# A change to a kernel

A Trainium2 kernel in raw Bass. Each change is traced through the code before it is run; then its result is given, and at the end why.

## The inputs

From the reference program:

~~~python
D_MODEL = 1024
BATCH = 1
SEQ = 256
DEPTH = 2
N_DENSE = (DEPTH + 1) // 2
N_MOE = DEPTH // 2
MLA_HEADS = 8
MLA_NOPE = 64
MLA_ROPE = 32
MLA_QK = MLA_NOPE + MLA_ROPE
MLA_V = 64
MLA_Q_RANK = D_MODEL // 4
MLA_KV_RANK = D_MODEL // 4
ROPE_BASE = 10000.0
Q_BLOCK = 128
GLA_HEADS = 4
GLA_DK = 64
GLA_DV = 128
GLA_GATE_RANK = 16
GLA_TAU = 16.0
GLA_CHUNK = 16
POOL_WINDOWS = (2, 4, 8, 16)
POOL_GROUP = 128
POOL_WIDTH = 4 * POOL_GROUP
N_BRANCH = 3
BRANCH_WIDTH = 512
D_FF = 2816
N_EXPERTS = 8
TOP_K = 2
D_EXPERT = 1408
EPS = 1e-6
IN_SPLITS = (MLA_Q_RANK, MLA_KV_RANK, MLA_ROPE,
             GLA_HEADS * GLA_DK, GLA_HEADS * GLA_DK, GLA_HEADS * GLA_DV, GLA_GATE_RANK, GLA_HEADS * GLA_DV,
             POOL_WIDTH, N_BRANCH * D_MODEL)
D_IN = sum(IN_SPLITS)
kernel_name = 'hybrid_mla_gla_pool_gated_moe'
_drawn_inputs = setup_inputs
def setup_inputs(seed: int = 0) -> dict:
    key = jax.random.key(seed)
    ks = jax.random.split(key, 32)
    f32 = jnp.float32
    def w(k, shape, fan_in):
        return jax.random.normal(k, shape, f32) * fan_in ** -0.5
    def gain(k, shape):
        return 1.0 + 0.05 * jax.random.normal(k, shape, f32)
    x = jax.random.normal(ks[0], (BATCH, SEQ, D_MODEL), f32)
    offset = jax.random.randint(ks[1], (BATCH, 1), 0, 1024, dtype=jnp.int32)
    positions = jnp.arange(SEQ, dtype=jnp.int32)[None, :] + offset
    return {
        'x': x,
        'positions': positions,
        'g_mix': gain(ks[2], (DEPTH, D_MODEL)),
        'w_in': w(ks[3], (DEPTH, D_MODEL, D_IN), D_MODEL),
        'g_cq': gain(ks[4], (DEPTH, MLA_Q_RANK)),
        'w_uq': w(ks[5], (DEPTH, MLA_Q_RANK, MLA_HEADS * MLA_QK), MLA_Q_RANK),
        'g_ckv': gain(ks[6], (DEPTH, MLA_KV_RANK)),
        'w_ukv': w(ks[7], (DEPTH, MLA_KV_RANK, MLA_HEADS * (MLA_NOPE + MLA_V)), MLA_KV_RANK),
        'g_qk_q': gain(ks[8], (DEPTH, MLA_QK)),
        'g_qk_k': gain(ks[9], (DEPTH, MLA_QK)),
        'w_gla_gate_up': w(ks[10], (DEPTH, GLA_GATE_RANK, GLA_HEADS * GLA_DK), GLA_GATE_RANK),
        'b_gla_gate': 0.1 * jax.random.normal(ks[11], (DEPTH, GLA_HEADS * GLA_DK), f32),
        'g_gla_out': gain(ks[12], (DEPTH, GLA_DV)),
        'w_pool': w(ks[13], (DEPTH, len(POOL_WINDOWS), POOL_GROUP, POOL_GROUP), POOL_GROUP),
        'pool_scale': gain(ks[14], (DEPTH, POOL_WIDTH)),
        'w_branch': w(ks[15], (DEPTH, N_BRANCH, BRANCH_WIDTH, D_MODEL), BRANCH_WIDTH),
        'w_out': w(ks[16], (DEPTH, D_MODEL, D_MODEL), D_MODEL),
        'g_ffn': gain(ks[17], (DEPTH, D_MODEL)),
        'w_ffn_gate': w(ks[18], (N_DENSE, D_MODEL, D_FF), D_MODEL),
        'w_ffn_up': w(ks[19], (N_DENSE, D_MODEL, D_FF), D_MODEL),
        'w_ffn_down': w(ks[20], (N_DENSE, D_FF, D_MODEL), D_FF),
        'w_router': w(ks[21], (N_MOE, D_MODEL, N_EXPERTS), D_MODEL),
        'w_exp_gate': w(ks[22], (N_MOE, N_EXPERTS, D_MODEL, D_EXPERT), D_MODEL),
        'w_exp_up': w(ks[23], (N_MOE, N_EXPERTS, D_MODEL, D_EXPERT), D_MODEL),
        'w_exp_down': w(ks[24], (N_MOE, N_EXPERTS, D_EXPERT, D_MODEL), D_EXPERT),
    }
def setup_inputs(seed=0):
    import zlib
    import numpy as np
    out = dict(_drawn_inputs(seed))
    spreads = {}
    factors = {'g_cq': 3.548, 'g_ckv': 2.795, 'g_qk_q': 4.46, 'g_qk_k': 4.525}
    for name, (base, spread) in spreads.items():
        noise = np.random.default_rng([zlib.crc32(name.encode()), seed]).standard_normal(out[name].shape)
        drawn = base * np.exp(spread * noise) if base else spread * noise
        out[name] = __import__('jax').numpy.asarray(drawn.astype(out[name].dtype))
    for name, factor in factors.items():
        out[name] = (out[name] * factor).astype(out[name].dtype)
    return out
~~~

## The kernel

This version passes the check below. Parts that the changes do not touch are left out, as marked.

~~~python
import concourse.bass as bass
from concourse import mybir
from contextlib import ExitStack
import numpy as np
D, T, DEPTH, P = 1024, 256, 2, 128
KD = D // P
TT = T // P
H, NOPE, ROPE, DV = 8, 64, 32, 64
QK = NOPE + ROPE
HALF = ROPE // 2
RANK = D // 4
KR = RANK // P
# ... lines 13 to 16 left out
NG = len(WINDOWS)
# ... lines 18 to 41 left out
HALF_OF = {f"{c}{g}": 2 * UNIT_LOADS.index(f"{c}{g}") for c in "GUD" for g in range(len(GROUPS))}
# ... lines 43 to 46 left out
RW = 4
BATCHES = [(0, 2), (2, 3), (5, 3)]
BATCH_IN = {1: 1, 3: 2}
BATCH_AFTER = {j: k for k, j in enumerate((7, 8, 9, 10, 13, 14, 15, 16))}
# ... lines 51 to 57 stand in the diff
    what = list(EXPERT_AFTER.get(j, ()))
    if e == 0 and j == INFO_AFTER:
        what.append(("info", 0))
    if e in BATCH_IN and j in BATCH_AFTER:
# ... lines 62 to 72 left out
def place_aux():
# ... lines 74 to 77 left out
    for e in range(NE):
        for j in range(HALVES):
            for what, x in expert_after(e, j):
                if what == "info":
                    take(("info", 0), 0)
                elif what == "tr":
# ... lines 84 to 90 left out
    bank, n = AUX[key]
# ... lines 92 to 95 left out
PIECES = 4
# ... lines 97 to 108 left out
W_IN = {"va": (C_GV, 256), "vb": (C_GV + 256, 272), "cq": (C_Q, 256), "ckv": (C_KV, 288), "gq": (C_GQ, 256), "gk": (C_GK, 256),
# ... lines 110 to 117 left out
HALF_K = {"oga": 0, "ogb": 1}
PIECE_WORDS = {x: KD // (2 if x in HALF_K else 1) // PIECES * W_IN[x][1] if x in W_IN else 512 for x in SPLIT}
OPEN = ["oga"] + [f"g{i}" for i in range(0, 12, 2)] + ["out0", "out1"]
USED = [PIECES if x in OPEN else PIECES - 1 for x in SPLIT]
# ... lines 122 to 126 left out
def half_place(j):
    i = j // 2
    half = 0 if UNIT_LOADS[i][0] == "D" else j % 2
    same = [x for x in range(i % NSLOT, len(UNIT_LOADS), NSLOT) if half == 0 or UNIT_LOADS[x][0] != "D"]
    return half, len(same), same.index(i)
NB = 6
QUADS = [f"{a}{hf}" for a in range(TT) for hf in range(2)]
MIX_USES = (["hm00", "hm01", "va", "hm10", "hm11", "vb0", "vb1", "cq", "ckv0", "ckv1", "gq", "lt0", "lt1", "lr", "gk"]
# ... lines 135 to 138 left out
            + [f"v{v}c{c}" for v in (0, 1) for c in range(2)] + ["o3"]
            + [f"v{v}c{c}" for v in range(2, LEVELS + 1) for c in range(2)] + ["go0", "go1"]
            + [f"b0{hf}{a}" for hf in range(2) for a in range(2)] + ["b200", "b201", "yt0", "yt1", "b210", "b211"]
            + ["b100", "b101", "b110", "b111", "mt00", "mt01", "w00", "w01", "mt10", "mt11", "w10", "w11",
# ... lines 143 to 148 stand in the diff
        b, turn = turn, (turn + 1) % NB
        where[(L, name)] = (b, count[b])
        count[b] += 1
# ... lines 152 to 154 left out
USE, MIX_END = place_uses()
def hybrid_trunk(nc, A, out):
# ... lines 157 to 159 left out
    ADD, SUB, MUL, MAX, MIN = ALU.add, ALU.subtract, ALU.mult, ALU.max, ALU.min
    ctx = ExitStack()
    with ctx:
# ... lines 163 to 168 left out
        def sem(name):
            if name not in sems:
                sems[name] = ctx.enter_context(nc.semaphore(name))
            return sems[name]
        ring = sb("ring", [P, NSLOT, SLOT])
        x_tok = sb("x_tok", [P, TT, D])
        hT, = over(("hT", [P, KD, T], F32))
# ... lines 176 to 213 left out
        _, yA_hi, yA_lo = over(("scr_low", [P, 2048], F32), ("yA_hi", [P, KB, T], F32R), ("yA_lo", [P, KB, T], F32R))
# ... lines 215 to 220 left out
        mg_hi, mg_lo = over(("mg_hi", [P, KD, T], F32R), ("mg_lo", [P, KD, T], F32R))
        _, yB_hi, yB_lo = over(("qk_low", [P, 2048], F32), ("yB_hi", [P, KB, T], F32R), ("yB_lo", [P, KB, T], F32R))
        y_parts = {0: (yA_hi, yA_lo), 2: (yB_hi, yB_lo), 1: (yA_hi, yA_lo)}
        psel, _, pall = over(("psel", [P, TT, NE, CAP], F32R), ("qk_mid", [P, 512], F32), ("pall", [P, TT, NE, CAP], F32R))
# ... lines 225 to 237 left out
        ident = sb("ident", [P, P])
# ... lines 239 to 282 left out
        _, rt8, rf8, msel, wt, pos = (us[:, P + i * TT * NE:P + (i + 1) * TT * NE].rearrange("p (a e) -> p a e", a=TT)
                                       for i in range(6))
# ... lines 285 to 305 left out
        def use(L, name):
            b, n = USE[(L, name)]
            return PS[:, b, :], sem(f"bank_full{b}"), sem(f"bank_free{b}"), n
# ... lines 309 to 354 left out
        def rest_lo(dve, u, j):
# ... lines 356 to 358 left out
            hi, lo = split_parts(u, j)
            dve.tensor_tensor(lo, ring[:, (j // 2) % NSLOT, w0:w0 + words], hi.bitcast(F32), SUB).then_inc(sem(f"lo_ready{b}"), 1)
        def rest_half(dve, u, j, part):
# ... lines 362 to 365 left out
            hi, lo = (x[:, part * n:(part + 1) * n] for x in split_parts(u, j))
# ... lines 367 to 377 left out
        def piece_done(eng, L, name, p):
# ... lines 379 to 383 left out
            if p < PIECES - 1 or last in OPEN:
                eng.wait_ge(sem("piece_used"), sum(USED) * before + sum(USED[:y]) + p + 1)
# ... lines 386 to 390 left out
        def piece_no(L, name, p):
            return PIECES * (len(SPLIT) * L + SPLIT_NO[name]) + p
        def piece_of(L, name, p):
            n = PIECE_WORDS[name]
            s, _ = slot_of(L, name)
            return ring[:, s, p * n:(p + 1) * n], m_hi[:, p, 0:n], m_lo[:, p, 0:n]
        block = ctx.enter_context(nc.Block())
        @block.sync
        def _(sp):
            x_rows = A["x"].rearrange("b (a p) d -> p (b a) d", p=P)
            sp.dma_start(x_tok[:, 0, :], x_rows[:, 0, :]).then_inc(sem("x_in0"), 16)
# ... lines 402 to 404 left out
            def mixer_read(L, name):
                if name in SPLIT:
                    sp.wait_ge(sem("m_lo_ready"), piece_no(L, name, PIECES - 1) + 1)
# ... lines 408 to 412 left out
            def mixer_load(L, name):
                s, _ = slot_of(L, name)
                i = LOADS.index(name)
                if i == NSLOT - 1 and L == 0:
                    sp.wait_ge(use(-1, "par")[1], 1)
# ... lines 418 to 421 left out
                def put(src, cols, first=0):
                    kk = src.shape[0] // P
                    dst = ring[:, s, first:first + kk * cols].rearrange("p (k c) -> p k c", k=kk)
                    sp.dma_start(dst, kp(src)).then_inc(sem(f"slot_full{s}"), 16)
                if name == "va" and L == 0:
                    c0, cn = W_IN[name]
# ... lines 428 to 431 left out
                elif name in HALF_K:
                    c0, cn = W_IN[name]
                    kh = HALF_K[name]
                    put(w_in[L, kh * 512:(kh + 1) * 512, c0:c0 + cn], cn)
                elif name in W_IN:
                    c0, cn = W_IN[name]
# ... lines 438 to 442 left out
                elif name == "pool":
                    dst = ring[:, s, 0:NG * P].rearrange("p (g c) -> p g c", g=NG)
                    sp.dma_start(dst, A["w_pool"][L].rearrange("g p c -> p g c")).then_inc(sem(f"slot_full{s}"), 16)
# ... lines 446 to 448 left out
                elif name in GATE_LOADS:
                    j, kh = divmod(int(name[1:]), 2)
                    put(w_in[L, kh * 512:(kh + 1) * 512, C_G + j * 512:C_G + (j + 1) * 512], 512)
                else:
                    kh, c = divmod(int(name[3]), 2)
                    put(A["w_out"][L, kh * 512:(kh + 1) * 512, c * 512:(c + 1) * 512], 512)
            def unit_loads(kind, wg, wu, wd, x, uo):
                wg, wu, wd = wg[x], wu[x], wd[x]
                for i, name in enumerate(UNIT_LOADS):
# ... lines 458 to 466 left out
                    for half in range(2):
                        dst = ring[:, s, half * words:(half + 1) * words]
                        if name[0] == "D":
                            if half:
                                src = wd[g0 * P:(g0 + gn) * P, :].rearrange("(k p) c -> p k c", p=P)
                                dst = ring[:, s, 0:gn * D].rearrange("p (k c) -> p k c", k=gn)
                                sp.dma_start(dst, src).then_inc(sem(f"half_full{s}0"), 16)
                        else:
# ... lines 475 to 477 left out
                            sp.dma_start(dst.rearrange("p (k c) -> p k c", k=KD // 2), src).then_inc(sem(f"half_full{s}{half}"), 16)
            for i, name in enumerate(LOADS):
                mixer_load(0, name)
                if i == 0:
                    sp.dma_start(x_tok[:, 1, :], x_rows[:, 1, :]).then_inc(sem("x_in1"), 16)
# ... lines 483 to 509 left out
        def _(pe):
            def begin(L, name):
                bank, full, free, n = use(L, name)
                if n >= 1:
                    pe.wait_ge(free, n)
                return bank, full
# ... lines 516 to 521 left out
            def evacuated(L, name):
                _, _, free, n = use(L, name)
                pe.wait_ge(free, n + 1)
            def turn_h(L, which, a, c):
                w = 2 * L + (which == "hf")
                bank, full = begin(L, f"{which}{a}{c}")
                if w == 2 * DEPTH - 1:
                    evacuated(L, f"w{c}{a}")
                    rows = x_tok
                else:
                    pe.wait_ge(sem("xn_ready"), norm_block(w, a, c) + 1)
                    rows = xn
                for i in range(4):
                    mm = pe.transpose(bank[:, i * P:(i + 1) * P], rows[:, a, (4 * c + i) * P:(4 * c + i + 1) * P], ident[:, :])
                mm.then_inc(full, 1)
# ... lines 537 to 541 left out
            def used_piece(mm, L, name, p, full=None):
                if p < PIECES - 1 or name in OPEN:
                    mm.then_inc(sem("piece_used"), 1)
                else:
                    mm.then_inc(full, 1)
            def by_pieces(L, name, groups, x_hi=h_hi, x_lo=h_lo, k0=0, total=KD, ahead={}, opening={}):
                cols = W_IN[name][1] if name in W_IN else 512
                per = PIECE_WORDS[name] // cols
                for p in range(PIECES):
                    if p in ahead:
                        ahead[p]()
                    pe.wait_ge(sem("m_lo_ready"), piece_no(L, name, p) + 1)
                    _, hi, lo = piece_of(L, name, p)
                    hi, lo = (x.rearrange("p (k c) -> p k c", c=cols) for x in (hi, lo))
                    for g, (full, dsts) in enumerate(groups):
                        if p == 0 and g in opening:
                            opening[g]()
                        for x, (dst, c0, m, a) in enumerate(dsts):
                            for k in range(per):
                                kt = k0 + p * per + k
                                w = slice(c0, c0 + m)
                                t = slice(0, T) if a is None else slice(a * P, (a + 1) * P)
                                whi, wlo, xhi, xlo = hi[:, k, w], lo[:, k, w], x_hi[:, kt, t], x_lo[:, kt, t]
                                for y, (ww, xx) in enumerate(((whi, xhi), (whi, xlo), (wlo, xhi))):
                                    l, r = (ww, xx) if a is None else (xx, ww)
                                    mm = pe.matmul(dst, l, r, start=(kt == 0 and x == 0 and y == 0),
                                                   stop=(kt == total - 1 and y == 2), skip_group_check=True)
                        if p == PIECES - 1 and name not in OPEN and g < len(groups) - 1:
                            mm.then_inc(full, 1)
                    used_piece(mm, L, name, p, full)
            def token_after_token(L, name, dsts, fulls, x_hi=h_hi, x_lo=h_lo, k0=0, total=KD, between={}, source=None):
                cols = W_IN[name][1] if name in W_IN else 512
                per = PIECE_WORDS[name] // cols
                for a in range(TT):
                    for p in range(PIECES):
                        for ahead in between.get((a, p), ()):
                            ahead()
                        if a == 0:
                            pe.wait_ge(sem("m_lo_ready"), piece_no(L, name, p) + 1)
                        _, hi, lo = piece_of(L, name, p)
                        hi, lo = (x.rearrange("p (k c) -> p k c", c=cols) for x in (hi, lo))
                        for k in range(per):
                            kt = k0 + p * per + k
                            if source and kt % 4 == 0:
                                evacuated(L, f"{source}{a}{kt // 4}")
                            t = slice(a * P, (a + 1) * P)
                            for y, (xx, ww) in enumerate(((x_hi, hi), (x_lo, hi), (x_hi, lo))):
                                mm = pe.matmul(dsts[a], xx[:, kt, t], ww[:, k, :],
                                               start=(kt == 0 and y == 0 and (a == 0 or fulls[0] is not None)),
                                               stop=(kt == total - 1 and y == 2), skip_group_check=True)
                        if a == TT - 1:
                            used_piece(mm, L, name, p, fulls[a])
                    if a == 0 and fulls[0] is not None:
                        mm.then_inc(fulls[0], 1)
# ... lines 596 to 601 left out
            def zeros(n, b):
                for _ in range(n):
                    pe.matmul(PS[:, b, :], zb[:, :], zb[:, :].unsqueeze(1).broadcast_to([P, 4, P]), start=True, stop=True,
                              skip_group_check=True)
# ... lines 606 to 609 left out
            def parameters():
                pe.wait_ge(sem("params_in"), 16 * len(PARAMS))
                bank, full = begin(-1, "par")
                pe.transpose(bank[:, 0:NPAR], ring[0:NPAR, NSLOT - 1, 0:P], ident[0:NPAR, 0:NPAR]).then_inc(full, 1)
            def mixer(L):
# ... lines 615 to 618 left out
                token_after_token(L, "va", [bank[:, a * 256:(a + 1) * 256] for a in range(TT)], [None, full],
                                  between={(0, 2 if L else 3): [lambda: turn_h(L, "hm", 1, 0)], (1, 0): [lambda: turn_h(L, "hm", 1, 1)]}, source="hm")
                if L == 0:
                    parameters()
                groups = []
# ... lines 624 to 629 left out
                groups = []
# ... lines 631 to 665 left out
                for kh in range(2):
                    by_pieces(L, f"og{'ab'[kh]}", [(full, [(bank, 0, 512, a)]) for a, (bank, full) in enumerate(out_gates)],
                              k0=kh * KD // 2)
# ... lines 669 to 687 left out
                def gate(i, ahead={}):
                    groups = []
                    if i == 0:
                        pe.wait_ge(sem("rnb_set"), 2 * L + 1)
                    for a in range(TT):
                        groups.append((sem(f"gate_full{a}"), [(PS[:, 6 + a, :], 0, 512, a)]))
# ... lines 694 to 803 left out
                def branch(n, hf, ahead={}):
                    groups = []
                    for a in range(TT):
                        bank, full = begin(L, f"b{n}{hf}{a}")
                        groups.append((full, [(bank, 0, 512, a)]))
                    pe.wait_ge(sem("y_lo_ready"), (NBR + 1) * L + {0: 1, 2: 2, 1: 4}[n])
                    by_pieces(L, f"br{n}{hf}", groups, *y_parts[n], total=KB, ahead=ahead)
                def turn_merged(hf, tokens=range(TT)):
                    for a in tokens:
                        bank, full = begin(L, f"mt{hf}{a}")
                        pe.wait_ge(sem("merged"), 4 * L + 2 * hf + a + 1)
                        for i in range(4):
# ... lines 816 to 831 stand in the diff
                branch(2, 0)
                turn_y()
                branch(2, 1)
                branch(1, 0)
                branch(1, 1, {2: lambda: turn_merged(0)})
                w0 = [begin(L, f"w0{a}") for a in range(TT)]
                evacuated(L, "mt00"), evacuated(L, "mt01")
# ... lines 839 to 845 stand in the diff
                    turn_h(L, "hf", 0, 1)
            def mixer_left(L, b):
                pe.wait_ge(sem(f"bank_free{b}"), MIX_END[L][b])
            def used(mm, u, j):
                mm.then_inc(sem(f"split_used{half_buffer(u, j)[0]}"), 1)
            def parts(u, j):
                wait_hi(pe, u, j)
                wait_lo(pe, u, j)
                hi, lo = split_parts(u, j)
                if UNIT_LOADS[j // 2][0] != "D":
                    hi, lo = (x.rearrange("p (k c) -> p k c", k=KD // 2) for x in (hi, lo))
                return hi, lo
            def dense(u, first=False):
                def three(dst, whi, wlo, xhi, xlo, start, stop):
                    pe.matmul(dst, whi, xhi, start=start, stop=False, skip_group_check=True)
                    pe.matmul(dst, whi, xlo, start=False, stop=False, skip_group_check=True)
                    return pe.matmul(dst, wlo, xhi, start=False, stop=stop, skip_group_check=True)
                def down(a, j, hi, lo):
                    g0, gn = GROUPS[int(UNIT_LOADS[j // 2][1])]
                    tok = slice(a * P, (a + 1) * P)
                    for x in range(gn):
                        t, c = divmod((j % 2) * gn + x, 2)
                        w = slice(x * 512, (x + 1) * 512)
                        mm = three(PS[:, 4 + 2 * a + c, :], hid_hi[:, g0 + t, tok], hid_lo[:, g0 + t, tok],
                                   hi[:, w], lo[:, w], False, False)
                    return mm
                for j in range(HALVES):
# ... lines 873 to 878 left out
                    hi, lo = parts(dense_unit(u), j)
# ... lines 880 to 893 left out
                    else:
                        up = name[0] == "U"
                        for t in range(g0, g0 + gn):
# ... lines 897 to 901 left out
                            for k in range(KD // 2):
                                kt = (j % 2) * KD // 2 + k
                                if first and j < 2 and t == g0 and k == 0:
                                    evacuated(0, f"hf0{j}"), evacuated(0, f"hf1{j}")
                                c = slice((t - g0) * P, (t - g0 + 1) * P)
                                mm = three(PS[:, tile_bank(t), up * T:(up + 1) * T], hi[:, k, c], lo[:, k, c],
                                           h_hi[:, kt, :], h_lo[:, kt, :], kt == 0, kt == KD - 1)
                            if up and j % 2 == 1 and t < g0 + gn - 1:
                                mm.then_inc(sem("tile_full"), 1)
                            if first and j == 0 and t == g0:
                                turn_h(0, "hf", 1, 1)
# ... lines 913 to 915 left out
                if not first:
                    for a in range(TT):
                        for j in range(HALVES - NSPLIT, HALVES):
                            if a == 1 and j == HALVES - 1:
                                turn_h(1, "hm", 0, 0), turn_h(1, "hm", 0, 1)
                            mm = down(a, j, *parts(dense_unit(u), j))
                            if a == 1:
# ... lines 923 to 938 stand in the diff
                dense(i)
# ... lines 940 to 955 stand in the diff
                e0, ne = BATCHES[0]
                n = ne * CAP
                for part, rows in enumerate((htok_hi, htok_lo)):
                    done = sem(("htok_hi_ready", "htok_lo_ready")[part])
                    for a in tokens:
                        pe.wait_ge(done, a + 1 if pair < KD // 4 else TT + a + 1)
                        for i in range(2):
                            t = 2 * pair + i
                            mm = pe.matmul(PS[:, 2 * pair + part, i * n:(i + 1) * n], rows[:, a, t * P:(t + 1) * P],
                                           psel[:, a, e0:e0 + ne, :], start=(a == 0 and i == 0), stop=(a == TT - 1),
                                           skip_group_check=True)
                    if a == TT - 1:
                        mm.then_inc(sem(("first_hi_full", "first_lo_full")[part]), 1)
            def first_gathered(r, pairs):
                pe.wait_ge(sem("first_hi_copied"), KD // 2 * r + pairs)
                pe.wait_ge(sem("first_lo_copied"), KD // 2 * r + pairs)
# ... lines 972 to 975 left out
            pe.matmul(rank_of[1], tri, msel[:, 1, :], start=False, stop=True, skip_group_check=True).then_inc(sem("rank_full"), 1)
            zeros(LEAD_ZEROS[2], LAST_BANK)
            def gather(r, batch, k):
                e0, ne = BATCHES[batch]
                for part, rows in enumerate((htok_hi, htok_lo)):
# ... lines 981 to 1017 left out
            def expert(r, e, n):
# ... lines 1019 to 1046 left out
                for j in range(HALVES):
# ... lines 1048 to 1050 left out
                    hi, lo = parts(expert_unit(n), j)
# ... lines 1052 to 1108 left out
        def _(pool):
# ... lines 1110 to 1142 left out
            for L in range(DEPTH):
# ... lines 1144 to 1168 left out
                for g, w in enumerate(WINDOWS):
# ... lines 1170 to 1173 left out
                _, f, _, n = use(L, "pt7")
# ... lines 1175 to 1178 left out
            _, f, _, n = use(DEPTH - 1, "pl1")
# ... lines 1180 to 1182 left out
                               channel_multiplier=-1).then_inc(sem("tri_ready"), 1)
            y = out.rearrange("b (a p) d -> p (b a) d", p=P)
            for a in range(TT):
                for c in range(2):
                    _, _, free, n = use(DEPTH - 1, f"w{c}{a}")
                    pool.wait_ge(free, n + 1)
                pool.dma_start(y[:, a, :], x_tok[:, a, :]).then_inc(sem("residual_out"), 16)
            pool.wait_ge(sem("residual_out"), 16 * TT)
            def rows_added(r):
                pool.wait_ge(sem("rows_known"), r + 1)
                for e in range(NE):
                    n = r * NE + e
                    pool.wait_ge(sem("first_ready"), n + 1)
# ... lines 1196 to 1217 left out
        def _(act):
            rows = ring[:, NSLOT - 1, 0:P]
            act.dma_start(gain, A["g_mix"][0:1, :].broadcast_to([P, D])).then_inc(sem("gain_in"), 16)
# ... lines 1221 to 1228 left out
            def full(L, name):
                bank, f, free, n = use(L, name)
                act.wait_ge(f, n + 1)
                return bank, free
            def freed(L, name):
                _, _, free, n = use(L, name)
                act.wait_ge(free, n + 1)
# ... lines 1236 to 1239 left out
            def split(L, name, pieces=range(PIECES)):
                s, r = slot_of(L, name)
                if (L, name) == (0, "va") and max(pieces) < PIECES // 2:
# ... lines 1243 to 1245 left out
                for p in pieces:
                    piece_done(act, L, name, p)
                    raw, hi, _ = piece_of(L, name, p)
                    act.activation(hi, raw, ACT.Copy).then_inc(sem("m_hi_ready"), 1)
            FIRST, LAST = range(PIECES - 1), [PIECES - 1]
            def load_gain(w):
                act.dma_start(gain, A[("g_mix", "g_ffn")[w % 2]][w // 2:w // 2 + 1, :].broadcast_to([P, D])).then_inc(sem("gain_in"), 16)
            def squared(w, a):
# ... lines 1254 to 1257 left out
                act.activation(squares, x_tok[:, a, :], ACT.Square, accum_out=ssn[:, a:a + 1]).then_inc(sem("squared"), 1)
            def roots(w):
                act.wait_ge(sem("squared"), 2 * w + 2)
                act.activation(inv_rms(w), ssn[:, :], ACT.Sqrt, bias=eps[:, 0:1], scale=1.0 / D).then_inc(sem("rn_ready"), 1)
            def high(w, a, c):
# ... lines 1263 to 1269 stand in the diff
            def token_high(a, c):
                d = slice(c * 512, (c + 1) * 512)
                act.wait_ge(sem("xn_ready"), norm_block(2 * DEPTH - 1, a, c) + 1)
                act.activation(htok_hi[:, a, d], xn[:, a, d], ACT.Copy).then_inc(sem("htok_hi_ready"), 1)
            def spread(w):
                act.wait_ge(sem("rnb_full"), w + 1)
                act.activation(rnb[:, :], PS[:, 6, 0:T], ACT.Copy).then_inc(sem("rnb_set"), 1)
            def mixer(L):
# ... lines 1278 to 1285 left out
                if L == 0:
                    bank, free = full(-1, "par")
                    act.activation(par[:, :], bank[:, 0:NPAR], ACT.Copy).then_inc(free, 1)
                    freed(-1, "par")
                    c = PCOL["g_qk_q"]
                    act.activation(par[NOPE:QK, c:c + 2 * DEPTH], ones[NOPE:QK, 0:2 * DEPTH], ACT.Copy).then_inc(sem("gains_ready"), 1)
# ... lines 1292 to 1309 left out
                for a in range(TT):
# ... lines 1311 to 1313 left out
                    act.activation(krt[:, 0, a, :], bank[:, RANK:RANK + ROPE], ACT.Copy, scale=inv_rms(w, a)).then_inc(sem("kr_in"), 1)
                act.wait_ge(sem("latent_inverse"), L + 1)
                for a in range(TT):
                    bank, free = full(L, f"ckv{a}")
                    act.activation(latn[:, a, RANK:2 * RANK], bank[:, 0:RANK], ACT.Copy, scale=rl[:, 2 + a:3 + a]).then_inc(free, 1)
# ... lines 1319 to 1363 left out
                for x in QUADS:
                    a, hf = int(x[0]), int(x[1])
                    bank, free = full(L, f"tq{x}")
                    act.activation(q[:, 4 * hf:4 * hf + 4, a * P:(a + 1) * P], bank[0:QK, :].rearrange("p (h t) -> p h t", h=4),
                                   ACT.Copy, scale=pcol("g_qk_q", L, QK)).then_inc(free, 1)
# ... lines 1369 to 1427 left out
                def turned(h):
# ... lines 1429 to 1432 left out
                    act.activation(PT[:, h % 2, :], bank[:, 0:3 * P], ACT.Copy).then_inc(free, 1)
                def values(i):
                    bank, free = full(L, f"o{i}")
                    act.activation(ys[:, i, :], bank[:, 0:T], ACT.Copy).then_inc(free, 1)
# ... lines 1437 to 1468 left out
                split(L, "out3", FIRST)
                high(w + 1, 0, 0), high(w + 1, 1, 0)
                split(L, "out3", LAST)
                if L == DEPTH - 1:
                    token_high(0, 0), token_high(1, 0)
                for j in range(2):
                    round_hi(act, (L, 0), j, L, 0)
# ... lines 1476 to 1481 stand in the diff
                round_hi(act, (L, 0), 2, L, 0)
                if L < DEPTH - 1:
                    load_gain(w + 2)
# ... lines 1485 to 1487 left out
            def dense(u, first=False):
                def gate_up(g):
# ... lines 1490 to 1494 left out
                    act.activation(hid_hi[:, g0:g0 + gn, :], hidf[:, 0:gn, :], ACT.Copy).then_inc(sem("hid_hi_ready"), 1)
                for j in range(HALVES):
                    for _, g in DENSE_AFTER.get(j - NSPLIT, ()):
# ... lines 1498 to 1515 left out
            def first_tokens(r, pair):
                e0, ne = BATCHES[0]
                act.wait_ge(sem("first_hi_full"), KD // 2 * r + pair + 1)
# ... lines 1519 to 1521 left out
            def rows_out(r, e, n):
# ... lines 1523 to 1532 left out
                act.activation(ye[0:CAP, e % 2, 0:512], PS[0:CAP, 6, :], ACT.Copy, scale=rw[0:CAP, e:e + 1]).then_inc(sem("first_ready"), 1)
            def expert(r, e, n):
                for j in range(HALVES + 1):
                    if j == ESPLIT - 1 and e > 0:
                        rows_out(r, e - 1, n - 1)
                    for what, g in high_after(e, j - ESPLIT):
# ... lines 1539 to 1548 left out
                        elif what == "tr":
# ... lines 1550 to 1552 left out
                            act.activation(hdT_hi[:, g0:g0 + gn, :], PS[:, 4 + b, 0:gn * CAP].rearrange("p (k c) -> p k c", k=gn),
                                           ACT.Copy).then_inc(sem("hdT_hi_ready"), 1)
# ... lines 1555 to 1558 left out
            def one_pass(r):
# ... lines 1560 to 1562 left out
                if isinstance(r, int):
# ... lines 1564 to 1567 left out
                    act.wait_ge(sem("rn_set"), 2 * DEPTH)
                    act.activation(rsp[:, :, 0], inv_rms(2 * DEPTH - 1), ACT.Copy).then_inc(sem("rsp_ready"), 1)
# ... lines 1570 to 1582 left out
        def _(dve):
            step = Chain(dve, sem("dve_step"))
            def full(L, name):
                bank, f, free, n = use(L, name)
                dve.wait_ge(f, n + 1)
                return bank, free
            def freed(L, name):
                _, _, free, n = use(L, name)
                dve.wait_ge(free, n + 1)
# ... lines 1592 to 1630 left out
            def rope_factors():
                dve.wait_ge(sem("rope_tables"), 1)
                dve.wait_ge(sem("grope_in"), 16 * 2 * DEPTH)
# ... lines 1634 to 1661 left out
            def gained(w, a, c):
# ... lines 1663 to 1666 left out
                dve.tensor_tensor(xn[:, a, d], x_tok[:, a, d], gain[:, d], MUL).then_inc(sem("xn_ready"), 1)
# ... lines 1668 to 1691 left out
            def split(L, name, pieces=range(PIECES)):
                for p in pieces:
                    dve.wait_ge(sem("m_hi_ready"), piece_no(L, name, p) + 1)
                    raw, hi, lo = piece_of(L, name, p)
                    dve.tensor_tensor(lo, raw, hi.bitcast(F32), SUB).then_inc(sem("m_lo_ready"), 1)
            FIRST, LAST = range(PIECES - 1), [PIECES - 1]
            def mixer(L):
# ... lines 1699 to 1881 left out
                def y_low(n):
                    i = (0, 2).index(n)
                    dve.wait_ge(sem("y_hi_ready"), 2 * L + i + 1)
                    hi, lo = y_parts[n]
# ... lines 1886 to 1930 left out
                def yt_low(a):
                    bank, free = full(L, f"yt{a}")
                    hi, lo = (y[:, :, a * P:(a + 1) * P] for y in y_parts[1])
                    dve.wait_ge(sem("yt_hi_ready"), 2 * L + a + 1)
                    dve.scalar_tensor_tensor(lo, bank.rearrange("p (h t) -> p h t", t=P), pcol("g_gla_out", L),
                                             hi.bitcast(F32), MUL, SUB).then_inc(free, 1)
                    freed(L, f"yt{a}")
                    dve.engine_nop().then_inc(sem("y_lo_ready"), 1)
                def gated(n, m):
# ... lines 1940 to 1942 left out
                    dst = merged[:, a, hf * 512:(hf + 1) * 512] if n == 0 else g
                    dve.scalar_tensor_tensor(dst, g, 1.0, bank, ADD, MUL).then_inc(free, 1)
                def merge(n, m):
                    hf, a = divmod(m, 2)
                    g = gates[:, 2 * n + hf, a, :]
                    dst = merged[:, a, hf * 512:(hf + 1) * 512]
                    freed(L, f"b{n}{hf}{a}")
                    ins = dve.tensor_tensor(dst, dst, g, ADD)
# ... lines 1951 to 1954 left out
                def merged_low(m):
                    hf, a = divmod(m, 2)
                    bank, free = full(L, f"mt{hf}{a}")
                    y = (slice(None), slice(4 * hf, 4 * hf + 4), slice(a * P, (a + 1) * P))
                    dve.wait_ge(sem("mg_hi_ready"), 4 * L + m + 1)
                    dve.tensor_tensor(mg_lo[y], bank.rearrange("p (k t) -> p k t", t=P), mg_hi[y].bitcast(F32), SUB).then_inc(free, 1)
# ... lines 1961 to 1967 left out
                yt_low(0), yt_low(1)
                split(L, "br10", [0]), merge(2, 0), split(L, "br10", [1]), merge(2, 1), split(L, "br10", [2, 3])
                gated(2, 2), split(L, "br11", [0]), gated(2, 3), split(L, "br11", [1]), merge(2, 2)
# ... lines 1971 to 1976 stand in the diff
                    dve.scalar_tensor_tensor(x, bank, 0.5, x, MUL, ADD).then_inc(free, 1)
                    freed(L, f"w{c}{a}")
                split(L, "out0", [0])
# ... lines 1980 to 1987 left out
                x_plus(0, 0)
                split(L, "out1", LAST)
                x_plus(0, 1)
                gained(w + 1, 0, 0), gained(w + 1, 1, 0)
                split(L, "out3", FIRST)
                if L < DEPTH - 1:
                    low(w + 1, 0, 0), low(w + 1, 1, 0)
                    split(L, "out3", LAST)
                else:
                    split(L, "out3", LAST)
                    token_low(0, 0), token_low(1, 0)
                if L < DEPTH - 1:
                    rest_lo(dve, (L, 0), 0)
                x_plus(1, 0), gained(w + 1, 0, 1)
                if L == DEPTH - 1:
# ... lines 2003 to 2010 stand in the diff
                    rest_half(dve, (L, 0), 1, 1)
                if L < DEPTH - 1:
                    low(w + 1, 0, 1)
# ... lines 2014 to 2080 left out
            def first_tokens(r, pair):
                e0, ne = BATCHES[0]
                dve.wait_ge(sem("first_lo_full"), KD // 2 * r + pair + 1)
# ... lines 2084 to 2142 left out
            def most_rows():
                step(dve.tensor_tensor(rsm[:, 0:2], rt8[:, :, 1], rt8[:, :, 0], SUB))
                inverse(2 * DEPTH - 1)
                dve.tensor_tensor(rsm[:, 0:2], rsm[:, 0:2], inv_rms(2 * DEPTH - 1), MUL).then_inc(sem("logit_gap"), 1)
                dve.wait_ge(sem("rsp_ready"), 1)
                dve.tensor_tensor(rsp[:, :, 1], inv_rms(2 * DEPTH - 1), rsp[:, :, 0].bitcast(F32), SUB).then_inc(sem("rsp_ready"), 1)
# ... lines 2149 to 2207 left out
        self.eng, self.sem, self.n = eng, sem, 0
# ... lines 2209 to 2232 left out
~~~

## The check

Each version is built for the chip and then run in the instruction-level simulator with its race detector on. The run must end, and the outputs must be finite and agree with the reference within bounds. A version can fail by a data race, a semaphore race, a deadlock, NaN or inf, wrong values, a read of memory that it has not written, or a refusal by the build. The simulator fills memory that was never written with NaN and refuses most reads of bytes that still belong to an earlier tile.

## Change 1, to the kernel above

~~~diff
--- before.py
+++ after.py
@@ -51,7 +51,7 @@
 TSLOTS = 5
 LOGIT_BANKS = (6, 7)
 EARLY, EARLY_PAIRS = 4, 3
-LEAD_ZEROS = (3, 3, 2)
+LEAD_ZEROS = (2, 2, 2)
 DB = 4
 ROWS_DONE = NE + 1
 def expert_after(e, j):
@@ -143,6 +143,7 @@
                "hf00", "hf10", "hf01", "hf11"])
 USES = [(L, u) for L in range(DEPTH) for u in MIX_USES]
 USES[5:5] = [(-1, "par")]
+USES.insert(USES.index((DEPTH - 1, "w11")) + 1, (DEPTH - 1, "w12"))
 def place_uses():
     where, count, ends, turn = {}, [0] * NB, [], 0
     for L, name in USES:
@@ -816,16 +817,35 @@
                             mm = pe.transpose(bank[:, i * P:(i + 1) * P],
                                               merged[:, a, (4 * hf + i) * P:(4 * hf + i + 1) * P], ident[:, :])
                         mm.then_inc(full, 1)
+                def last_out(opened):
+                    between = {(1, 1): [lambda: turn_h(L, "hf", 0, 1), lambda: logits(0, 0, 4)],
+                               (1, 2): [lambda: logits(0, 4, 8)], (1, 3): [lambda: logits(1, 0, 4)]}
+                    for step, (a, c0, n) in enumerate(((0, 0, 512), (1, 0, 256), (1, 256, 256))):
+                        dst, full = opened[step]
+                        for p in range(PIECES):
+                            for ahead in between.get((step, p), ()):
+                                ahead()
+                            if step == 0:
+                                pe.wait_ge(sem("m_lo_ready"), piece_no(L, "out3", p) + 1)
+                            _, hi, lo = piece_of(L, "out3", p)
+                            t, w = slice(a * P, (a + 1) * P), slice(c0, c0 + n)
+                            for y, (xx, ww) in enumerate(((mg_hi, hi), (mg_lo, hi), (mg_hi, lo))):
+                                mm = pe.matmul(dst[:, w], xx[:, 4 + p, t], ww[:, w], start=False,
+                                               stop=(p == PIECES - 1 and y == 2), skip_group_check=True)
+                            if step == 2 and p < PIECES - 1:
+                                mm.then_inc(sem("piece_used"), 1)
+                        mm.then_inc(full, 1)
                 def out_part(m, opened, ahead={}):
                     kh, c = divmod(m, 2)
-                    if m == 3:
-                        token_after_token(L, "out3", [b for b, _ in opened], [f for _, f in opened], mg_hi, mg_lo, 4,
-                                          between={} if L < DEPTH - 1 else {
-                                              (1, 1): [lambda: turn_h(L, "hf", 0, 1), lambda: logits(0, 0)],
-                                              (1, 2): [lambda: logits(0, 1)], (1, 3): [lambda: logits(1, 0)]})
+                    if m == 3 and L == DEPTH - 1:
+                        last_out(opened)
+                    elif m == 3:
+                        token_after_token(L, "out3", [b for b, _ in opened], [f for _, f in opened], mg_hi, mg_lo, 4)
                     else:
-                        by_pieces(L, f"out{m}", [(f, [(b, 0, 512, a)]) for a, (b, f) in enumerate(opened)], mg_hi, mg_lo, 4 * kh,
-                                  ahead=ahead)
+                        groups = [(f, [(b, 0, 512, a)]) for a, (b, f) in enumerate(opened)]
+                        if len(opened) > TT:
+                            groups[1:] = [(f, [(b[:, x * 256:(x + 1) * 256], x * 256, 256, 1)]) for x, (b, f) in enumerate(opened[1:])]
+                        by_pieces(L, f"out{m}", groups, mg_hi, mg_lo, 4 * kh, ahead=ahead)
                 def turn_first_half():
                     turn_h(L, "hf", 0, 0), turn_h(L, "hf", 1, 0)
                 branch(0, 0), branch(0, 1)
@@ -839,7 +859,7 @@
                 out_part(0, w0, {2: lambda: turn_merged(1, [0]), 3: lambda: turn_merged(1, [1])})
                 evacuated(L, "mt10"), evacuated(L, "mt11")
                 out_part(2, w0)
-                w1 = [begin(L, f"w1{a}") for a in range(TT)]
+                w1 = [begin(L, f"w1{a}") for a in range(TT + (L == DEPTH - 1))]
                 out_part(1, w1, {PIECES - 1: turn_first_half})
                 out_part(3, w1)
                 if L < DEPTH - 1:
@@ -923,16 +943,32 @@
                                 used(mm, dense_unit(u), j)
                         if a == 0:
                             mm.then_inc(sem("down_full"), 1)
-            def logits(a, c):
-                if c == 0:
+            def logits(a, k0, k1):
+                if k0 == 0:
                     pe.wait_ge(sem(f"gate_free{a}"), gate_no(2, 0))
                     pe.wait_ge(sem("router_ready"), 1)
-                evacuated(1, f"hf{a}{c}")
-                for i in range(4 * c, 4 * c + 4):
+                if (a, k1) == (TT - 1, 6):
+                    pe.wait_ge(sem("last_turned_read"), 1)
+                else:
+                    evacuated(1, f"hf{a}{k0 // 4}")
+                for i in range(k0, k1):
                     mm = pe.matmul(PS[:, LOGIT_BANKS[a], 0:NE], hT[:, i, a * P:(a + 1) * P], wr[:, i, :],
                                    start=(i == 0), stop=(i == KD - 1))
-                if c:
+                if k1 == KD:
                     mm.then_inc(sem("logits_full"), 1)
+            def turn_last():
+                bank, full = begin(1, "hf11")
+                for i in range(4):
+                    if i == 0:
+                        evacuated(1, "w11")
+                    if i == 2:
+                        zeros(LEAD_ZEROS[0], USE[(1, "hf00")][0])
+                        pe.wait_ge(sem("last_turned_read"), 1)
+                        evacuated(1, "w12")
+                    mm = pe.transpose(bank[:, i * P:(i + 1) * P], x_tok[:, 1, (4 + i) * P:(5 + i) * P], ident[:, :])
+                    if i == 1:
+                        mm.then_inc(sem("last_half_turned"), 1)
+                mm.then_inc(full, 1)
             mixer(0)
             dense(0, first=True)
             with pe.Fori(1, NDENSE) as i:
@@ -940,16 +976,16 @@
             mixer(1)
             rank_of = PS[:, LOGIT_BANKS[0], NE:2 * NE], PS[:, LOGIT_BANKS[0], 2 * NE:3 * NE]
             totals = PS[:, LOGIT_BANKS[1], NE:2 * NE]
-            idle_bank = USE[(1, "w10")][0]
+            idle_bank = USE[(1, "hf00")][0]
             LAST_BANK = LOGIT_BANKS[1]
             pe.wait_ge(sem("tri_ready"), 1)
             pe.wait_ge(sem("msel_ready"), 1)
             pe.matmul(rank_of[1], ones[:, :], msel[:, 0, :], start=True, stop=False, skip_group_check=True)
             pe.matmul(rank_of[0], tri, msel[:, 0, :], start=False, stop=True, skip_group_check=True).then_inc(sem("rank_full"), 1)
-            zeros(LEAD_ZEROS[0], idle_bank)
-            turn_h(1, "hf", 1, 1)
+            turn_last()
+            logits(1, 4, 6)
             zeros(LEAD_ZEROS[1], idle_bank)
-            logits(1, 1)
+            logits(1, 6, 8)
             for b in range(NB):
                 mixer_left(1, b)
             def first_gather(r, pair, tokens):
@@ -1263,7 +1299,9 @@
                 bank, free = full(w // 2, f"{('hm', 'hf')[w % 2]}{a}{c}")
                 x = bank.rearrange("p (k t) -> p k t", t=P)
                 k = slice(4 * c, 4 * c + 4)
-                if w == 2 * DEPTH - 1:
+                if w == 2 * DEPTH - 1 and (a, c) == (1, 1):
+                    act.activation(hT[:, 6:8, a * P:(a + 1) * P], x[:, 2:4, :], ACT.Copy).then_inc(free, 1)
+                elif w == 2 * DEPTH - 1:
                     act.activation(hT[:, k, a * P:(a + 1) * P], x, ACT.Copy).then_inc(free, 1)
                 else:
                     act.activation(h_hi[:, k, a * P:(a + 1) * P], x, ACT.Copy).then_inc(sem("h_hi_ready"), 1)
@@ -1476,6 +1514,11 @@
                 high(w + 1, 0, 1)
                 if L == DEPTH - 1:
                     token_high(0, 1)
+                if L == DEPTH - 1:
+                    act.wait_ge(sem("last_half_turned"), 1)
+                    bank, _, _, _ = use(L, "hf11")
+                    act.activation(hT[:, 4:6, P:2 * P], bank[:, 0:2 * P].rearrange("p (k t) -> p k t", t=P), ACT.Copy)\
+                       .then_inc(sem("last_turned_read"), 1)
                 high(w + 1, 1, 1)
                 if L == DEPTH - 1:
                     token_high(1, 1)
@@ -1971,6 +2014,16 @@
                 split(L, "br11", [2]), merge(2, 3)
                 gated(1, 0), merge(1, 0), gated(1, 1), merge(1, 1)
                 split(L, "br11", [3])
+                def first_of_last():
+                    bank, free = full(L, "w11")
+                    x = x_tok[:, 1, 512:768]
+                    dve.scalar_tensor_tensor(x, bank[:, 0:256], 0.5, x, MUL, ADD).then_inc(free, 1)
+                def rest_of_last():
+                    bank, free = full(L, "w12")
+                    x = x_tok[:, 1, 768:D]
+                    dve.scalar_tensor_tensor(x, bank[:, 256:512], 0.5, x, MUL, ADD).then_inc(free, 1)
+                    freed(L, "w11")
+                    freed(L, "w12")
                 def x_plus(c, a):
                     bank, free = full(L, f"w{c}{a}")
                     x = x_tok[:, a, c * 512:(c + 1) * 512]
@@ -2003,8 +2056,11 @@
                     rest_lo(dve, (L, 0), 0)
                     token_low(0, 1)
                     chosen(0)
+                    first_of_last()
                     rest_half(dve, (L, 0), 1, 0)
-                x_plus(1, 1)
+                    rest_of_last()
+                else:
+                    x_plus(1, 1)
                 gained(w + 1, 1, 1)
                 if L == DEPTH - 1:
                     placed(0), selected(0, *BATCHES[0])
~~~

### Trace

1. Hunks in order.
 - `LEAD_ZEROS` goes from (3,3,2) to (2,2,2).
 - `(1,"w12")` is inserted in `USES` after `(1,"w11")`, which rotates the later banks.
 - `last_out` and a new `out_part` split token 1 of out1/out3 over banks w11 and w12. They touch `m_hi`, `m_lo`, `piece_used` and the bank_full semaphores.
 - `w1` opens three banks when L=1.
 - `logits(a,k0,k1)` and `turn_last` are new, with semaphores `last_half_turned` and `last_turned_read`. `idle_bank` becomes hf00's bank.
 - On ScalarE, `high` writes only `hT[:, 6:8]` for the last block, and an added activation writes `hT[:, 4:6, P:2*P]`.
 - On VectorE, `first_of_last` and `rest_of_last` replace `x_plus(1, 1)` when L=1. They write `x_tok[:, 1, 512:768]` and `x_tok[:, 1, 768:D]`.
 - No hunk touches the GpSimd block.

2. Bank rotation. Number w10's bank 0. The list runs w00, w01, mt10, mt11, w10, w11, w12, hf00, hf10, hf01, hf11 over NB = 6. So w00 is 2, w01 3, mt10 4, mt11 5, w10 0, w11 1, w12 2, hf00 3, hf10 4, hf01 5, hf11 0. Previously hf00 was 2 and hf11 was 5. Each use needs one full and one free. w12 gets full from step 2 of `last_out` and free from `rest_of_last`. hf11 gets full at the end of `turn_last` and free from `high`. The counts are consistent with `n`.

3. Could `begin(L, "w12")` deadlock? It waits for w00 to be freed, which is VectorE's `x_plus(0, 0)`. That needs w00's full from out2, which TensorE issued before. `x_plus(0, 0)` stands before `split(L, "out1", LAST)`, and `out1` splits wait on ScalarE rounding and pieces of out2. hf00 now waits for w01, freed by `x_plus(0, 1)`, which follows `split(L, "out1", LAST)`; that split needs nothing from the blocked transpose. No cycle appears in the printed lines (1980 to 1987 are left out).

4. out1 with three groups. Group 0 is token 0, 512 columns. Group 1 is w11 columns 0:256 with weight columns 0:256; group 2 is w12 columns 256:512 with weight columns 256:512. Each has its own bank, and `start` holds at kt=0, y=0, so each bank's bits are cleared once. out1 is in `OPEN`, so only `piece_used` is incremented, four times. `USED` agrees.

5. `last_out`. `PIECE_WORDS` for out3 is 512 and cols 512, so per = 1 and k = 4+p. Step 0 waits for all four `m_lo_ready` counts. Step 1 writes `w11[:, 0:256]`, step 2 `w12[:, 256:512]`, all with `start=False`. Step 2 increments `piece_used` for p = 0, 1, 2, that is 3 = PIECES-1, and the last matmul increments w12's full. The sum of products is unchanged.

6. `between` at step 1: p=1 runs hf01 and logits(0,0,4), p=2 logits(0,4,8), p=3 logits(1,0,4). `evacuated(1, f"hf{a}{k0 // 4}")` gives hf00, hf01, hf10, the right blocks. `logits_full` is incremented once for each token, by `k1 == KD`. The accumulation start is at i=0 only, and bank 7 is not cleared between logits(1,0,4) and (1,4,6): the rank matmuls in between go to bank 6.

7. `turn_last`. `begin(1,"hf11")` waits for w10's free. Does ScalarE read bank 0 while TensorE writes it? After i=1 TensorE writes zeros to bank 3, already evacuated because logits(0,0,4) waited for hf00. Then `pe.wait_ge(sem("last_turned_read"), 1)` stands before i=2. That closes the collision. The half `x_tok[:, 1, 512:768]` is ordered by `evacuated(1, "w11")`, and the second half by `evacuated(1, "w12")`. logits(1,4,6) waits for `last_turned_read`, and logits(1,6,8) for hf11's free.

8. Order of waits across engines. VectorE runs `chosen(0)`, `first_of_last`, `rest_half`, `rest_of_last`. TensorE's `msel_ready` wait presumably comes from `chosen(0)`, whose body is left out; it precedes the new pieces in program order. ScalarE waits for `last_half_turned` after `token_high(0, 1)`; TensorE reaches that increment needing only w11's free. Nothing in the printed lines closes a circle.

9. VectorE itself. `gained(w + 1, 1, 1)` reads `x_tok[:, 1, 512:]`. `rest_of_last` ends in `freed(L, "w11")` and `freed(L, "w12")`, so both writes are complete by then. PSUM operands: one PSUM tensor input plus SBUF `x`, legal.

10. Who else reads `x_tok[:, 1, :]` after the last update? GpSimd: for a=1 it runs `_, _, free, n = use(DEPTH - 1, f"w{c}{a}")` and `pool.wait_ge(free, n + 1)` for c = 0, 1, so w01 and w11. Then comes `pool.dma_start(y[:, a, :], x_tok[:, a, :])`, all 1024 columns. Formerly w11's free came from `x_plus(1, 1)`, which wrote columns 512:1024. Now w11's free comes from `first_of_last`, which writes only 512:768. Columns 768:1024 are written by `rest_of_last`, whose increment goes to w12's free, in bank 2.

11. Is another line ordering it? The free semaphore of bank 1 reaches n+1 at w11's evacuation, and no later use in bank 1 raises it. Bank 3's w01 free does not cover w12 either. The waits printed just before the loop, on pl1 and for tri, are on earlier stages. In the printed loop nothing waits for w12. After `first_of_last`, VectorE still has `rest_half` and the waits for w12's full, while GpSimd may already issue the DMA. The Trainium skill's page on DMA says that a wait happens on the issuing sequencer before dispatch and that the DMA engines themselves do not wait on semaphores, so nothing later holds the read back.

12. Consequence: a DMA read of `x_tok[:, 1, 768:1024]` and VectorE's write of the same bytes are unordered. Stale columns could also reach `y`, the unfinished residual. The later wait on `residual_out` orders only what follows the DMA.

13. Ranking. The new bank places, counts, piece releases and transpose halves hold up. The GpSimd output DMA misses the new w12 release on every schedule, so the race detector should flag that pair when both have run. Wrong output values would be the consequence and would be seen only at the end. Forecast: a data race on `x_tok` between `rest_of_last` and the residual output DMA.

Verdict before the run: it fails with a data race (chance of passing: 4 in 100).

### Result

The version failed with a data race.

~~~text
RaceCondition: Single-core race (core 0)
WRITE(x_tok) without proper synchronization with prior op READ(x_tok) that updates residual_out to 32, but this WRITE only waited on residual_out >= 0. The prior op is SDMA packets on SWDGE queue 0 (qPoolDynamic) engines 0,1,2,3,4,5,6,7,8,9,10,11,12,13,14,15 (#1 on engine 0).
Prior Instruction I-11721 :  PL DMACopy wait:S[bank_free0]>=35 out=[dt.float32@out_dram_set+131072:[[1024, 128], [1, 1024]]] in=[dt.float32@x_tok_set+1024:[[2048, 128], [1, 1024]]] queue=qPoolDynamic mode=Copy oob_is_err=True cce_op=AluOpType.bypass single_packet=False ant_dge_precooked=False  update:S[residual_out]+=16
Current Instruction I-17226 : DVE TensorScalarPtr wait:S[bank_full1]>=35 out=[dt.float32@x_tok_set+1792:[[2048, 128], [1, 256]]] in=[dt.float32@PS_set+768:[[4096, 128], [1, 256]], 0.5, dt.float32@x_tok_set+1792:[[2048, 128], [1, 256]]] op0=AluOpType.mult reverse0=False op1=AluOpType.add reverse1=False apply_transpose=False is_tensor_scalar_addr=False is_scalar_tensor_tensor=True is_tensor_tensor_scan=False negate_second_output=False  update:S[bank_free1]++1
~~~

## Trying a fix

Steps 10 to 12 found this fault. I-11721 is token 1's residual DMA, released by `bank_free0` >= 35 (w11). I-17226 is `rest_of_last`, awaiting `bank_full1` >= 35 and writing 256 columns from 1792 = 1024 + 768. The DMA must also wait for w12's release.

~~~diff
--- before.py
+++ after.py
@@ -1223,4 +1223,7 @@
                     _, _, free, n = use(DEPTH - 1, f"w{c}{a}")
                     pool.wait_ge(free, n + 1)
+                if a == TT - 1:
+                    _, _, free, n = use(DEPTH - 1, "w12")
+                    pool.wait_ge(free, n + 1)
                 pool.dma_start(y[:, a, :], x_tok[:, a, :]).then_inc(sem("residual_out"), 16)
             pool.wait_ge(sem("residual_out"), 16 * TT)
~~~

The DMA now follows both column updates of token 1. The added count is w12's own, and `rest_of_last` needs nothing that GpSimd does after this point, so no circle of waits appears. The remaining risk lies in left-out lines: the wait in `squared` and the release of out3's last piece may name only w11. The printed order puts the likely callers after w12's release, so a pass is expected. Chance of passing: 82 in 100.

The patched version passed the check.

The run confirms that w12's release was the missing order on the residual DMA; the patched version was not run on a chip. It cures the fault: of the two residual DMAs only block 1's gets another wait, and that wait orders the DMA after `rest_of_last`. The retained wait on w11 does no harm. The forecast's remarks on `squared` and out3's last piece guess at left-out lines, and the printed lines show no second place to mend.

## Why change 1 failed

The deciding rule, from the code and the message, is that a DMA must be ordered after every write whose result it is meant to read.

Before the change, `x_plus(1, 1)` wrote the whole second half of token block 1 in one instruction, and its increment was the release of w11 that GpSimd awaited.

On a chip the DMA could send out the old last 256 columns (not run).

The trace in hindsight. The forecast before the first run was right. Step 10 decided it, by listing GpSimd's waits against the columns each release now covers; step 11 followed it through.

Step 8 is false in "needing only w11's free". TensorE must first pass `tri_ready`, `msel_ready` and `begin(1, "hf11")`, which waits for w10's free, as step 7 itself says. No circle follows from that in the printed lines.

The banks of step 2 are relative to w10, and the message is consistent with them. Step 8 guessed at `chosen(0)`, step 3 left lines unseen, and step 11 judged the pl1 wait without its lines.

Step 11 is also false in counting tri among the printed waits: the printed line in the GpSimd block that names it ends in `.then_inc(sem("tri_ready"), 1)`, an increment. Its conclusion does not rest on that. The failing run does not settle the deadlock doubts; the pass of the patched version does, for the simulator.

To carry over. When one evacuation is split into two with separate release semaphores, list every reader of the destination on every engine, output DMAs in untouched code included, and check that each one is ordered after every part whose bytes it reads, by that part's own release or by another order that implies it.
